# A change to a kernel

A Trainium2 kernel in Tile for eight cores. Each change is traced through the code before it is run; then its result is given, and at the end why.

## The inputs

From the reference program:

~~~python
D_MODEL = 1024
BATCH = 1
SEQ = 1024
DEPTH = 2
N_Q_A = 8
N_KV_A = 2
HEAD_DIM_A = 64
W_A = N_Q_A * HEAD_DIM_A
W_KV_A = N_KV_A * HEAD_DIM_A
WINDOW = 128
BLOCK = 128
N_HEADS_B = 4
HEAD_DIM_B = 128
W_B = N_HEADS_B * HEAD_DIM_B
N_HEADS_C = 4
DK_C = 128
DV_C = 256
WK_C = N_HEADS_C * DK_C
WV_C = N_HEADS_C * DV_C
GATE_RANK = 16
GATE_TEMP = 16.0
N_MEM = 256
N_HEADS_M = 4
HEAD_DIM_M = 128
W_M = N_HEADS_M * HEAD_DIM_M
CHUNK = 16
EPS = 1e-6
MASK_VALUE = -1e30
MIN_GATE = 1e-30
N_EVEN = (DEPTH + 1) // 2
N_ODD = DEPTH // 2
EVEN_SIZES = (W_A, W_KV_A, W_KV_A, W_A, W_B, W_B, W_B, W_B, W_B, W_M, W_M)
ODD_SIZES = (WK_C, WK_C, WV_C, WV_C, GATE_RANK, GATE_RANK, W_M, W_M)
EVEN_IN = sum(EVEN_SIZES)
ODD_IN = sum(ODD_SIZES)
MIX_EVEN = W_A + W_B + W_M
MIX_ODD = WV_C + W_M
kernel_name = "hybrid_bidir_swa_hgrn2_gla_mem"
_drawn_inputs = setup_float32
def setup_float32(seed: int = 0) -> dict:
    key = jax.random.key(0)
    ks = jax.random.split(key, 18)
    nrm = lambda k, shape, scale: jax.random.normal(k, shape, jnp.float32) * scale
    return {
        "x": nrm(ks[0], (BATCH, SEQ, D_MODEL), 1.0),
        "mem": nrm(ks[1], (BATCH, N_MEM, D_MODEL), 1.0),
        "norm_even": 1.0 + nrm(ks[2], (N_EVEN, D_MODEL), 0.02),
        "w_in_even": nrm(ks[3], (N_EVEN, D_MODEL, EVEN_IN), D_MODEL ** -0.5),
        "sink": nrm(ks[4], (N_EVEN, N_Q_A), 0.5),
        "lb_param": nrm(ks[5], (N_EVEN, 2, W_B), 0.5),
        "hgrn_norm": 1.0 + nrm(ks[6], (N_EVEN, W_B), 0.02),
        "w_out_even": nrm(ks[7], (N_EVEN, MIX_EVEN, D_MODEL), MIX_EVEN ** -0.5),
        "norm_odd": 1.0 + nrm(ks[8], (N_ODD, D_MODEL), 0.02),
        "w_in_odd": nrm(ks[9], (N_ODD, D_MODEL, ODD_IN), D_MODEL ** -0.5),
        "w_gate_up": nrm(ks[10], (N_ODD, 2, GATE_RANK, WK_C), GATE_RANK ** -0.5),
        "b_gate": nrm(ks[11], (N_ODD, 2, WK_C), 0.1),
        "gla_norm": 1.0 + nrm(ks[12], (N_ODD, WV_C), 0.02),
        "w_out_odd": nrm(ks[13], (N_ODD, MIX_ODD, D_MODEL), MIX_ODD ** -0.5),
        "mem_norm": 1.0 + nrm(ks[14], (D_MODEL,), 0.02),
        "w_mem_kv": nrm(ks[15], (DEPTH, D_MODEL, 2 * W_M), D_MODEL ** -0.5),
        "final_norm": 1.0 + nrm(ks[16], (D_MODEL,), 0.02),
    }
def setup_float32(seed=0):
    import zlib
    import numpy as np
    out = dict(_drawn_inputs(seed))
    spreads = {}
    factors = {'norm_even': 4.539,
     'sink': 8.0,
     'hgrn_norm': 6.768,
     'norm_odd': 3.461,
     'b_gate': 3.184,
     'gla_norm': 6.894,
     'mem_norm': 8.0,
     'final_norm': 2.858}
    for name, (base, spread) in spreads.items():
        noise = np.random.default_rng([zlib.crc32(name.encode()), seed]).standard_normal(out[name].shape)
        drawn = base * np.exp(spread * noise) if base else spread * noise
        out[name] = __import__('jax').numpy.asarray(drawn.astype(out[name].dtype))
    for name, factor in factors.items():
        out[name] = (out[name] * factor).astype(out[name].dtype)
    return out
def setup_inputs():
    return {k: jnp.asarray(v).astype(jnp.bfloat16) for k, v in setup_float32(0).items()}
~~~

## The kernel

This version passes the check below. Parts that the changes do not touch are left out, as marked.

~~~python
import numpy as np
from concourse import mybir, bass
from concourse.libnrt import (
    TRN2_NUM_CORES_PER_NODE,
    PhysicalAddress,
    get_dma_mask_from_physical,
    logical_to_physical_core_id,
)
from concourse.kernels.custom_comms.operand import DstId, remote_transfer
from concourse.kernels.custom_comms.mesh import tile_mesh_allgather_device
BF = mybir.dt.bfloat16
F32 = mybir.dt.float32
AF = mybir.ActivationFunctionType
ALU = mybir.AluOpType
AX = mybir.AxisListType
G8 = [list(range(8))]
NODE = TRN2_NUM_CORES_PER_NODE
NEG = -1e30
def input_shard_spec():
    return {}
def _phys(node_id_4):
    return [logical_to_physical_core_id(lg, node_id_4, trn_type="TRN2") for lg in range(NODE)]
# ... lines 23 to 25 left out
    for lg, ps in enumerate(phys_of):
        rank = lg % 8
        base = lg - rank
        tg = targets(rank)
# ... lines 30 to 43 left out
class Group:
    def __init__(self, tc, outs, n):
        self.tc, self.outs, self.n = tc, outs, n
        self.cm = tc.collective(replica_groups=G8, shared_outs=outs, sems=n + 1)
        self.cc = self.cm.__enter__()
        self.passed = self.cc.remote_sem_update_broadcast(self.cc.sems[n]).ins
    def send(self, i, targets, src_of, dst_of, engines=16, ns=None, wait=True):
        cc, tc = self.cc, self.tc
        same = _writes(0, targets, engines) == _writes(1, targets, engines)
        for arm in tc.SwitchCoreId([mybir.EngineType.Pool], n=NODE if same else 4 * NODE):
            rank, ws = _writes(arm.node_id_4 & 1, targets, engines)[arm.pa.phys]
            tr = []
            for t, pd, m in ws:
                pa = PhysicalAddress.from_phys(pd)
                tr.append(remote_transfer(
                    dst_ids=[DstId(rid=pa.rid, pnc=pa.pnc)], dma_engine_mask=m,
                    remote_sem=cc.sems[i].sem, src=src_of(rank, t), dst=dst_of(rank, t)))
            cc.remote_dma_fused(tr)
        if wait:
            self.wait(i, engines, ns)
    def wait(self, i, engines, ns=None):
        self.cc.wait_inc(self.cc.sems[i], engines, acquire=[self.outs[i]], expected_ns=ns)
    def gather(self, src, halves, dst_of, ns=None):
        cc, tc = self.cc, self.tc
        phys = [_phys(0), _phys(1)]
        for arm in tc.SwitchCoreId([mybir.EngineType.Pool], n=NODE if phys[0] == phys[1] else 4 * NODE):
# ... lines 70 to 72 left out
            if rank == 0:
                for i, n in ((0, 48), (1, 32), (2, 48)):
                    cc.wait_inc(cc.sems[i], n, acquire=[self.outs[i]], expected_ns=ns)
            else:
                ps, pd = pn[lg], pn[lg - rank]
# ... lines 78 to 80 left out
                for i, sl in [(0, halves[0]), (2, halves[1])] if rank < 4 else [(1, slice(None))]:
                    cc.remote_dma_fused([remote_transfer(
                        dst_ids=[DstId(rid=pa.rid, pnc=pa.pnc)], dma_engine_mask=m,
                        remote_sem=cc.sems[i].sem, src=src[:, sl], dst=dst_of(rank)[:, sl])])
    def close(self, ns=None):
        self.cc.wait_inc(self.cc.sems[self.n], self.passed.remote_sem_inc(), acquire=[self.outs[-1]], expected_ns=ns)
        self.cm.__exit__(None, None, None)
def p2p(tc, outs, targets, src_of, dst_of, engines=16, ns=None):
    g = Group(tc, outs, 1)
    g.send(0, targets, src_of, dst_of, engines, ns)
    g.close()
def _half(r):
    return [r - r % 4 + j for j in range(4)]
def _masks():
    s = np.arange(32)[:, None]
    t = np.arange(32)[None, :]
    out = []
    for l in range(5):
        par = (s >> (l + 1)) == (t >> (l + 1))
        sb, tb = (s >> l) & 1, (t >> l) & 1
        out.append(par & (sb == 0) & (tb == 1))
        out.append(par & (sb == 1) & (tb == 0))
    out += [s == t, np.zeros((32, 32), bool)]
    m = np.stack(out, 1).astype(np.float32)
    return np.tile(m, (4, 1, 1)).reshape(128, 12 * 32)
def kernel(tc, ins, outs):
# ... lines 107 to 111 left out
    DBG = globals().get("DBG")
    def dbg(name, ap):
        if DBG is not None:
            d = nc.dram_tensor("dbg_" + name, list(ap.shape), ap.dtype)
            nc.sync.dma_start(out=d.ap() if hasattr(d, "ap") and callable(d.ap) else d[:], in_=ap)
# ... lines 117 to 133 left out
    with tc.sbuf_pool(name="sb", bufs=1) as sb, tc.sbuf_pool(name="wk", bufs=2) as wk, \
            tc.psum_pool(name="ps", bufs=1) as pp:
        nct = [0]
        def T(shape, dt=BF, pool=sb, **k):
            nct[0] += 1
            return pool.tile(shape, dt, name=f"t{nct[0]}", **k)
        def big():
            return pp.tile([128, 512], F32, name="psbig", tag="big", bufs=4)
        def trp():
            return pp.tile([128, 8, 128], BF, name="pstr", tag="tr", bufs=2)
        dma = nc.sync.dma_start
        mm = nc.tensor.matmul
        V = nc.vector
        ACT = nc.scalar.activation
        P = nc.gpsimd
# ... lines 149 to 161 left out
        def wload(dst, src, off, n):
            dma(out=dst, in_=src[:, bass.ds(off, n)].rearrange("(k p) n -> p k n", p=128))
# ... lines 164 to 199 left out
        glb = T([128, 256])
# ... lines 201 to 230 left out
        def warm(n, cols=512):
            p = big()
            for _ in range(n):
                mm(p[:, 0:cols], lhsT=zt[:, 0:128], rhs=zt[:, 0:cols], start=True, stop=True)
        maskt = cb[:, 512:896].rearrange("p (l t) -> p l t", t=32)
        def rstd(ms, n, rmul=None):
            r = T([128, n], F32)
            v = T([128, n], F32)
            P.tensor_scalar(v[:], ms, 1e-6, None, op0=ALU.add)
            P.tensor_tensor(r[:], v[:], mhalf[:, 0:n], op=ALU.pow)
            if rmul is not None:
                V.tensor_tensor(r[:], r[:], rmul, op=ALU.mult)
            return r
# ... lines 244 to 249 left out
        ET = mybir.EngineType
# ... lines 251 to 258 left out
        def hilo_t(src):
            p = trp()
            for k in range(8):
                nc.tensor.transpose(p[:, k, :], src[:, k * 128:(k + 1) * 128], ident)
            return p
        def act_pr(p, go):
            pr = T([128, 8, 128], F32, wk, tag="pr")
            for k in range(8):
                ACT(pr[:, k], p[:, k], AF.Copy, scale=gcol[:, go + k:go + k + 1])
            return pr
        def hilo(p, go, hi, lo):
            pr = act_pr(p, go)
            ACT(hi, pr[:], AF.Copy)
            return lambda: P.tensor_tensor(lo, pr[:], hi, op=ALU.subtract)
        def sumsq(src, dst):
            junk = T([128, 1024], BF, wk, tag="junk", bufs=1)
            ACT(junk[:], src, AF.Square, scale=1.0 / 32, accum_out=dst)
        def xstat_a(b0, b1):
            V.tensor_scalar(vx[:, b0:b1], ssx[:, b0:b1], 1e-6, None, op0=ALU.add)
            P.tensor_tensor(rx[:, b0:b1], vx[:, b0:b1], mhalf[:, b0:b1], op=ALU.pow)
        def xstat_b(b0, b1):
            for b in range(b0, b1):
                V.tensor_scalar(diag[:, b], ident, rx[:, b:b + 1], None, op0=ALU.mult)
        g8 = gcol[:, 0:8].unsqueeze(2).to_broadcast([128, 8, 128])
        xps = []
        for b in range(4):
            p = trp() if b < 2 else pp.tile([128, 8, 128], BF, name="pstr2", tag="lv", bufs=2)
# ... lines 286 to 294 left out
        def lo_of(b, pr):
            bl = slice(b * 128, (b + 1) * 128)
            P.tensor_tensor(xL[:, :, bl], pr[:], xT[:, :, bl], op=ALU.subtract)
        def v_lo(b):
            pr = T([128, 8, 128], F32, wk, tag="pr")
            V.tensor_tensor(pr[:], xps[b][:], g8, op=ALU.mult)
            lo_of(b, pr)
# ... lines 302 to 304 left out
        def proj_g(pairs, m, n=512, every=2048):
            p = big()
            nl = len(pairs)
            c = 0
            for i, (w, rhs) in enumerate(pairs):
                for k in range(8):
                    mm(p[0:m, 0:n], lhsT=w(k), rhs=rhs(k), start=(i == 0 and k == 0), stop=(i == nl - 1 and k == 7))
                    c += n
                    if c >= every and not (i == nl - 1 and k == 7):
                        c = 0
                        yield
            return p
        def now(gen):
            while True:
                try:
                    next(gen)
                except StopIteration as e:
                    return e.value
        def proj(w, m, rhs, n=512):
            return now(proj_g([(w, rhs)], m, n))
        def rowbc(b0, n, rB):
            p = big()
            mm(p[:, 0:n * 128], lhsT=onesf[:], rhs=diag[:, b0:b0 + n].rearrange("p b t -> p (b t)"), start=True, stop=True)
            ACT(rB, p[:, 0:n * 128], AF.Copy)
        rB = T([128, 640], F32, sb, tag="rB")
        rh = T([128, 5], F32)
        def split(p, n, mul, rb, hi, lo):
            f = T([128, 512], F32, wk, tag="spl")
            V.scalar_tensor_tensor(f[:, 0:n], p[:, 0:n], mul, rb, op0=ALU.mult, op1=ALU.mult)
            ACT(hi, f[:, 0:n], AF.Copy)
            P.tensor_tensor(lo, f[:, 0:n], hi, op=ALU.subtract)
        class Filler:
            def __init__(self, fns):
                def chain():
                    for f in fns:
                        yield from f()
                        yield
                self.it = chain()
            def step(self, n):
                for _ in range(n):
                    if next(self.it, self) is self:
                        return
        class Scan:
            def __init__(self, qraw, Qs, Ks, fs, ksum, dv):
                self.qraw, self.Qs, self.Ks, self.tots, self.ksum, self.dv = qraw, Qs, Ks, fs, ksum, dv
                self.msk = T([128, 11, 4, 32], BF, wk, tag="msk", bufs=1)
                self.lv = {}
                self.pend = None
                self.split, self.kpool, self.late = False, False, []
                self.W = T([128, 2, 16], F32, wk, tag="Wend", bufs=1)
            def small(self, slot, K, Q):
                t = slot // 4
                if t not in self.lv:
                    self.lv[t] = pp.tile([128, 4, 4, 32], F32, name="lv", tag="lv", bufs=2)
                for c in range(4):
                    for b in range(4):
                        o = c * 128 + b * 32
                        mm(self.lv[t][32 * b:32 * b + 32, slot % 4, c, :], lhsT=K[:, o:o + 32], rhs=Q[:, o:o + 32], start=True, stop=True)
                if slot % 4 == 3 or slot == 10:
                    self.pend = (t, 4 if t < 2 else 3)
            def masks(self):
                if self.pend is not None:
                    t, n = self.pend
                    self.pend = None
                    src, eng = self.lv[t], V
                    if self.split and t < 2:
                        src, eng = T([128, 4, 4, 32], BF, wk, tag=f"PTa{t}", bufs=1), P
                        ACT(src[:], self.lv[t][:], AF.Copy)
                    go = lambda: eng.tensor_tensor(self.msk[:, 4 * t:4 * t + n], src[:, 0:n],
                                                   maskt[:, 4 * t:4 * t + n, :].unsqueeze(2).to_broadcast([128, n, 4, 32]), op=ALU.mult)
                    if self.split and t < 2:
                        self.late.append(go)
                    else:
                        go()
            def level(self, l, d):
                s = 1 << l
                n2 = 256 >> l
                K, Q, t = self.Ks[d], self.Qs[d], self.tots[d]
                if l < 5:
                    self.small(2 * l + d, K, Q)
                    if l == 4 and d == 1:
                        self.small(10, self.ksum, self.qraw)
                elif l < 7:
                    if l == 5 and d == 0:
                        self.abig = pp.tile([128, 4, 128], F32, name="abig", tag="lv", bufs=2)
                    abig = self.abig
                    w = 32 if l == 5 else 64
                    for c in range(4):
                        for e in range(0, 128, 2 * w):
                            se, te = (e, e + w) if d == 0 else (e + w, e)
                            mm(abig[se:se + w, c, te:te + w], lhsT=K[:, c * 128 + se:c * 128 + se + w],
                               rhs=Q[:, c * 128 + te:c * 128 + te + w], start=True, stop=True)
                if l == 7:
                    if d == 0:
                        self.p7 = big()
                    for j in range(2):
                        se, te = (2 * j, 2 * j + 1) if d == 0 else (2 * j + 1, 2 * j)
                        mm(self.p7[:, (2 * d + j) * 128:(2 * d + j + 1) * 128], lhsT=K[:, se * 128:se * 128 + 128],
                           rhs=Q[:, te * 128:te * 128 + 128], start=True, stop=True)
                if l == 7 and d == 1:
                    self.A7 = T([128, 4, 128], BF, wk, tag="A7", bufs=1)
                    ACT(self.A7[:].rearrange("p a b -> p (a b)"), self.p7[:], AF.Copy)
                tv = t[:].rearrange("p (n two) -> p n two", two=2)
                nt = T([128, n2], F32, wk, tag=f"tot{l}_{d}", bufs=1)
                (P if l < 4 else V).tensor_tensor(nt[:], tv[:, :, 0], tv[:, :, 1], op=ALU.mult)
                Kv = K[:].rearrange("p (n two s) -> p n two s", two=2, s=s)
                Qv = Q[:].rearrange("p (n two s) -> p n two s", two=2, s=s)
                ke, qe = (0, 1) if d == 0 else (1, 0)
                V.tensor_tensor(Kv[:, :, ke, :], Kv[:, :, ke, :], tv[:, :, 1 - ke].unsqueeze(2).to_broadcast([128, n2, s]), op=ALU.mult)
                V.tensor_tensor(Qv[:, :, qe, :], Qv[:, :, qe, :], tv[:, :, 1 - qe].unsqueeze(2).to_broadcast([128, n2, s]), op=ALU.mult)
                self.tots[d] = nt
            def end_state(self, Vv):
                dv, Ks, tots, W = self.dv, self.Ks, self.tots, self.W
                n = tots[0].shape[1]
                V.tensor_copy(W[:, 0, n - 1:n], tabt[:, 4:5])
                V.tensor_copy(W[:, 1, 0:1], tabt[:, 5:6])
                for j in range(n - 2, -1, -1) if n <= 4 else ():
                    V.tensor_tensor(W[:, 0, j:j + 1], W[:, 0, j + 1:j + 2], tots[0][:, j + 1:j + 2], op=ALU.mult)
                if n > 4:
                    V.tensor_tensor_scan(W[:, 0, n - 2::-1], tots[0][:, n - 1:0:-1], onesf[:, 0:n - 1], tabt[:, 4:5], ALU.mult, ALU.mult)
                V.tensor_tensor_scan(W[:, 1, 1:n], tots[1][:, 0:n - 1], onesf[:, 0:n - 1], tabt[:, 5:6], ALU.mult, ALU.mult)
                Kc = [T([128, 512], BF, wk, tag=f"Kc{d}", bufs=1) for d in range(2)]
                for d in range(2):
                    (P if d and self.kpool else V).tensor_tensor(Kc[d][:].rearrange("p (n s) -> p n s", n=n), Ks[d][:].rearrange("p (n s) -> p n s", n=n),
                                    W[:, d, 0:n].unsqueeze(2).to_broadcast([128, n, 512 // n]), op=ALU.mult)
                yield
                ptr = big()
                for d in range(2):
                    for c in range(4):
                        mm(ptr[:, c * 128:(c + 1) * 128], lhsT=Kc[d][:, c * 128:(c + 1) * 128], rhs=ident, start=(d == 0 and c == 0), stop=(d == 1 and c == 3))
                KT = T([128, 4, 128], BF, wk, tag="KT", bufs=1)
                ACT(KT[:].rearrange("p a b -> p (a b)"), ptr[:], AF.Copy)
                yield
                u = big()
                for c in range(4):
                    mm(u[:, 0:dv], lhsT=KT[:, c, :], rhs=Vv[:, c, :], start=(c == 0), stop=(c == 3))
                snd = T([128, dv], BF, sb, tag="snd")
                ACT(snd[:], u[:, 0:dv], AF.Copy)
                if not hasattr(self, "R"):
                    self.open_remote()
                self.grp.send(0, lambda r: [r ^ 4], lambda r, t: snd[:], lambda r, t: self.R[:], 8, 3000)
                self.grp.close()
            def open_remote(self):
                self.R = T([128, self.dv], BF, sb, tag="R")
                self.grp = Group(tc, [self.R[:]], 1)
            def finish_levels(self):
                Ks, Qs, tots = self.Ks, self.Qs, self.tots
                self.p8 = [big(), big()]
                for d in range(2):
                    for j in range(2):
                        s0, t0 = (j, 256) if d == 0 else (2 + j, 0)
                        mm(self.p8[d][:, j * 256:(j + 1) * 256], lhsT=Ks[d][:, s0 * 128:s0 * 128 + 128], rhs=Qs[d][:, t0:t0 + 256], start=True, stop=True)
                ab = T([128, 2], F32, wk, tag="ab")
                V.tensor_tensor(ab[:, 0:1], tots[0][:, 0:1], tabt[:, 6:7], op=ALU.mult)
                V.tensor_tensor(ab[:, 1:2], tots[1][:, 1:2], tabt[:, 7:8], op=ALU.mult)
                Qc = self.Qc = [T([128, 512], BF, wk, tag=f"Qc{d}", bufs=1) for d in range(2)]
                A7 = self.A7
                A8 = T([128, 8, 128], BF, wk, tag="A8", bufs=1)
                ACT(A8[:, 0:4].rearrange("p a b -> p (a b)"), self.p8[0][:], AF.Copy)
                V.tensor_copy(A8[:, 4:8].rearrange("p a b -> p (a b)"), self.p8[1][:])
                for d, sl, sc in ((0, slice(0, 256), tabt[:, 5:6]), (0, slice(256, 512), ab[:, 0:1]),
                                  (1, slice(0, 256), ab[:, 1:2]), (1, slice(256, 512), tabt[:, 4:5])):
                    V.tensor_scalar(Qc[d][:, sl], Qs[d][:, sl], sc, None, op0=ALU.mult)
                self.off = {(0, 1): A7[:, 0], (2, 3): A7[:, 1], (1, 0): A7[:, 2], (3, 2): A7[:, 3],
                            (0, 2): A8[:, 0], (0, 3): A8[:, 1], (1, 2): A8[:, 2], (1, 3): A8[:, 3],
                            (2, 0): A8[:, 4], (2, 1): A8[:, 5], (3, 0): A8[:, 6], (3, 1): A8[:, 7]}
            def assemble(self):
                abig, msk = self.abig, self.msk
                for sl in range(11):
                    for b in range(4):
                        mm(abig[32 * b:32 * b + 32, :, 32 * b:32 * b + 32], lhsT=ident[:, 32 * b:32 * b + 32],
                           rhs=msk[:, sl], start=(sl == 0), stop=(sl == 10))
                self.A = T([128, 4, 128], BF, wk, tag="Acomb", bufs=1)
                ACT(self.A[:], abig[:], AF.Copy)
            def out_local(self, Vv, nears=(True, False), chunks=(0, 1, 2, 3)):
                dv, per = self.dv, 512 // self.dv
                if nears[0]:
                    self.pt = [big() for _ in range(4 // per)]
                self.po = [self.pt[c // per][:, (c % per) * dv:(c % per + 1) * dv] for c in range(4)]
                for near in nears:
                    for c in chunks:
                        for s in range(4):
                            if (s // 2 == c // 2) == near:
                                mm(self.po[c], lhsT=self.A[:, c, :] if s == c else self.off[(s, c)], rhs=Vv[:, s, :],
                                   start=(near and s % 2 == 0 and c % per == 0), stop=False)
            def out_remote(self, gate_of, mix_of, rscale):
                self.out_remote_mm()
                self.out_remote_norm(gate_of, mix_of, rscale)
            def out_remote_mm(self, chunks=(0, 1, 2, 3)):
                per = 512 // self.dv
                for c in chunks:
                    for d in range(2):
                        mm(self.po[c], lhsT=self.Qc[d][:, c * 128:(c + 1) * 128], rhs=self.R[:], start=False, stop=(d == 1 and c % per == per - 1))
            def out_remote_norm(self, gate_of, mix_of, rscale):
                dv = self.dv
                ss = T([128, 4], F32, wk, tag="ss4")
                for c in range(4):
                    junk = T([128, dv], BF, wk, tag="junk2")
                    ACT(junk[:], self.po[c], AF.Square, scale=dv ** -0.5, accum_out=ss[:, c:c + 1])
                for c0 in (0, 2):
                    r = rstd(ss[:, c0:c0 + 2], 2, None if rscale is None else rscale[:, c0:c0 + 2])
                    for c in (c0, c0 + 1):
                        V.scalar_tensor_tensor(mix_of(c), self.po[c], r[:, c - c0:c - c0 + 1], gate_of(c), op0=ALU.mult, op1=ALU.mult)
        def pv(PTs, Vs, n, gate, mix):
            p = big()
            ni = len(PTs)
            pvw = p[:, 0:ni * n].rearrange("p (i d) -> p i d", i=ni)
            for i in range(ni):
                for j in range(len(PTs[i])):
                    mm(pvw[:, i], lhsT=PTs[i][j], rhs=Vs[i][j], start=(j == 0), stop=(j == len(PTs[i]) - 1))
            yield
            V.tensor_tensor(mix, p[:, 0:ni * n].rearrange("p (i d) -> p i d", i=4), gate, op=ALU.mult)
        class MemAttn:
            SC = 128.0 ** -0.5
            def __init__(self, qs, l):
                self.qs, self.l, self.vm = qs, l, Vm[l]
                self.den = T([128, 4], F32, wk, tag="denm")
                self.PT = [None] * 4
                self.gd = T([128, 4, 128], F32, wk, tag="gdm", bufs=1)
            def scores(self, i2):
                p = big()
                pairs = [(0, 0)] if len(self.qs) == 1 else [(0, 0), (0, 1), (1, 0)]
                for i in range(2):
                    q0 = (i2 * 2 + i) * 128
                    for n, (a, c) in enumerate(pairs):
                        mm(p[:, i * 256:(i + 1) * 256], lhsT=self.qs[a][:, q0:q0 + 128], rhs=KmT[self.l][c][:], start=(n == 0), stop=(n == len(pairs) - 1))
                yield
                mx = T([128, 2], F32, wk, tag="mxm")
                V.reduce_max(mx[:], p[:].rearrange("p (i k) -> p i k", i=2), axis=AX.X)
                nm = T([128, 2], F32, wk, tag="nmm")
                V.tensor_scalar(nm[:], mx[:], -self.SC, None, op0=ALU.mult)
                yield
                Pm = T([128, 2, 256], BF, wk, tag="Pm")
                for i in range(2):
                    ACT(Pm[:, i], p[:, i * 256:(i + 1) * 256], AF.Exp, scale=self.SC, bias=nm[:, i:i + 1], accum_out=self.den[:, i2 * 2 + i:i2 * 2 + i + 1])
                yield
                t = trp()
                for i in range(2):
                    for mb in range(2):
                        nc.tensor.transpose(t[:, i * 2 + mb, :], Pm[:, i, mb * 128:(mb + 1) * 128], ident)
                PT = T([128, 4, 128], BF, wk, tag="PTm")
                ACT(PT[:], t[:, 0:4], AF.Copy)
                for i in range(2):
                    self.PT[i2 * 2 + i] = [PT[:, i * 2], PT[:, i * 2 + 1]]
            def prep(self, rscale, gate):
                rr = T([128, 4], F32, wk, tag="rr")
                V.reciprocal(rr[:], self.den[:])
                if rscale is not None:
                    V.tensor_tensor(rr[:], rr[:], rscale, op=ALU.mult)
                V.tensor_tensor(self.gd[:], gate, rr[:].unsqueeze(2).to_broadcast([128, 4, 128]), op=ALU.mult)
            def finish(self, mix):
                yield from pv(self.PT, [[self.vm[:, 0], self.vm[:, 1]]] * 4, 128, self.gd[:], mix)
# ... lines 557 to 561 left out
        def zmm(d, h):
            sl = slice(h * 256, (h + 1) * 256)
            for k in range(8):
                mm(zp[d][:, sl], lhsT=wZ[:, k, d * 128:(d + 1) * 128], rhs=xT[:, k, sl], start=(k == 0), stop=(k == 7))
# ... lines 566 to 592 left out
        for d in range(2):
            Q = T([128, 512], BF, sb, tag=f"Q{d}")
# ... lines 595 to 615 left out
        def f_iB():
            for i2 in range(2):
                p = big()
                for i in (2 * i2, 2 * i2 + 1):
                    for k in range(8):
                        mm(p[:, (i % 2) * 128:(i % 2) * 128 + 128], lhsT=xT[:, k, i * 128:(i + 1) * 128], rhs=wV[:, k, 64:192], start=(k == 0), stop=(k == 7))
                yield
                for i in (2 * i2, 2 * i2 + 1):
                    ACT(V0[:, i], p[:, (i % 2) * 128:(i % 2) * 128 + 128], AF.Copy, scale=rh[:, i:i + 1])
        def f_halo_stat():
            xstat_b(4, 5)
            rowbc(4, 1, rB[:, 512:640])
            yield
        def f_bias():
            for e in range(2):
                b = T([128, 384])
                V.tensor_scalar(b[:], cb[:, 128:512], tabt[:, e:e + 1], None, op0=ALU.mult)
                ed = T([128, 2, 128])
                V.tensor_scalar(ed[:, 0], b[:, 0:128], tabt[:, 2:3], None, op0=ALU.add)
                V.tensor_scalar(ed[:, 1], b[:, 256:384], tabt[:, 3:4], None, op0=ALU.add)
                biasv.append((b, ed))
            V.tensor_copy(sk[:], sinkb[:])
            yield
        def two(c0):
            w = lambda k: wQ[:, k, c0:c0 + 128]
            return [(w, xr), (w, xl)]
        def f_qA():
            p = yield from proj_g(two(0), 128, 512, 1024)
            split(p, 512, 0.125, rB[:, 0:512], qAh, qAl)
        def f_kA():
            p = yield from proj_g(two(128), 128, 512, 1024)
            split(p, 512, 1.0, rB[:, 0:512], kAh[:, 128:640], kAl[:, 128:640])
        def f_kAh():
            w = lambda k: wQ[:, k, 128:256]
            p = yield from proj_g([(w, lambda k: xT[:, k, 512:640]), (w, lambda k: xL[:, k, 512:640])], 128, 128)
            split(p, 128, 1.0, rB[:, 512:640], kAh[:, 0:128], kAl[:, 0:128])
            P.tensor_copy(kAh[:, 640:768], kAh[:, 0:128])
            P.tensor_copy(kAl[:, 640:768], kAl[:, 0:128])
        def f_vA():
            p = big()
            for i in range(5):
                for k in range(8):
                    mm(p[:, i * 64:(i + 1) * 64], lhsT=xT[:, k, i * 128:(i + 1) * 128], rhs=wV[:, k, 0:64], start=(k == 0), stop=(k == 7))
                if i == 2:
                    yield
            yield
            for i in range(4):
                ACT(Va[:, i + 1], p[:, i * 64:(i + 1) * 64], AF.Copy, scale=rx[:, i:i + 1])
            ACT(Va[:, 0], p[:, 256:320], AF.Copy, scale=rx[:, 4:5])
            ACT(Va[:, 5], p[:, 256:320], AF.Copy, scale=rx[:, 4:5])
        def f_qM():
            p = yield from proj_g(two(256), 128)
            yield
            split(p, 512, 1.0, rB[:, 0:512], qMh[:], qMl)
        ssm = T([128, 2], F32)
        mlo = [None] * 2
        def mem_block(b):
            mlo[b] = hilo(hilo_t(memx[:, b]), 8, mT[:, :, b * 128:(b + 1) * 128], mL[:, :, b * 128:(b + 1) * 128])
        dgm = T([128, 2, 128], F32)
        def mem_stat_a():
            for b in range(2):
                sumsq(memx[:, b], ssm[:, b:b + 1])
        def mem_stat_p():
            v = T([128, 2], F32)
            P.tensor_scalar(v[:], ssm[:], 1e-6, None, op0=ALU.add)
            P.tensor_tensor(rm[:], v[:], mhalf[:, 0:2], op=ALU.pow)
        def mem_stat():
            for b in range(2):
                V.tensor_scalar(dgm[:, b], ident, rm[:, b:b + 1], None, op0=ALU.mult)
        def mem_bc():
            rmB = env["rmB"] = T([128, 256], F32)
            p = big()
            mm(p[:, 0:256], lhsT=onesf[:], rhs=dgm[:].rearrange("p b t -> p (b t)"), start=True, stop=True)
            ACT(rmB[:], p[:, 0:256], AF.Copy)
# ... lines 690 to 701 left out
        def f_vm(l):
            p = big()
            for mb in range(2):
                for k in range(8):
                    mm(p[:, mb * 128:mb * 128 + 128], lhsT=mT[:, k, mb * 128:(mb + 1) * 128], rhs=wvm[:, k, l, :], start=(k == 0), stop=(k == 7))
            yield
            for mb in range(2):
                ACT(Vm[l][:, mb], p[:, mb * 128:mb * 128 + 128], AF.Copy, scale=rm[:, mb:mb + 1])
        def gate_into(dst, p, scale):
            tg = T([128, 384], F32, wk, tag="tg")
            ACT(tg[:], p[:, 0:384], AF.Tanh, scale=scale)
            V.scalar_tensor_tensor(dst, tg[:], 1.0, p[:, 0:384], op0=ALU.add, op1=ALU.mult)
        def f_gate0(i):
            p = big()
            for k in range(8):
                mm(p[:, 0:384], lhsT=xT[:, k, i * 128:(i + 1) * 128], rhs=wG[:, k, :], start=(k == 0), stop=(k == 7))
                if k == 4:
                    yield
            yield
            gate_into(gate0[:, i], p, rh[:, i:i + 1])
        def f_gB():
            P.tensor_tensor(gB[:], gate0[:, :, 128:256], hgb[:].unsqueeze(1).to_broadcast([128, 4, 128]), op=ALU.mult)
            yield
# ... lines 725 to 727 left out
        PTA = [None] * 4
        def f_attn(i):
# ... lines 730 to 765 left out
            PT = T([128, 6, 128], BF, wk, tag=f"PTa{i}", bufs=1)
# ... lines 767 to 787 left out
        fm = Filler([f_qA, f_kA])
        es = Filler([lambda: S0.end_state(V0)])
        for slot in range(16):
# ... lines 791 to 808 left out
            if slot == 11:
                mem_block(0)
            if slot == 13:
                halo_lo()
            if slot == 14:
                S0.assemble()
        S0.finish_levels()
        rowbc(4, 1, rB[:, 512:640])
        fm.step(99)
        mem_bc()
        now(f_bias())
        now(f_kAh())
        now(f_vA())
        mlo[0]()
        wout1 = []
        def wout1_load(j, tg, after=None):
            w = T([128, 4, 1024], BF, sb, tag=tg)
            if after is not None:
                V.tensor_copy(w[0:1, 0, 0:1], after)
            dma(out=w[:], in_=ins["w_out_odd"][0, j * 512:(j + 1) * 512, :].rearrange("(k p) n -> p k n", p=128))
            wout1.append(w)
        wout1_load(0, "xb")
        wout1_load(1, "xL")
        class Exchange:
            def __init__(self, w, ktile, pieces):
                self.w, self.ktile, self.pieces, self.ps = w, ktile, pieces, None
                self.recv = [T([128, 4, len(qs) * 128], BF, sb, tag=f"recv{len(qs)}") for qs in pieces]
                self.grp = Group(tc, [t[:] for t in self.recv], len(pieces))
            def send(self, j, mix, ns, between=None):
                qs = self.pieces[j]
                nq = len(qs)
                recv = self.recv[j]
                snd = T([128, 4, nq * 128], BF, sb, tag=f"send{nq}")
                for h in range(2):
                    if between is not None and h:
                        between()
                    p = trp()
                    for i in (2 * h, 2 * h + 1):
                        for n, q in enumerate(qs):
                            nc.tensor.transpose(p[:, (i % 2) * nq + n, :], mix[:, i, q * 128:(q + 1) * 128], ident)
                    pw = p[:, 0:2 * nq].rearrange("p (i n) t -> p i (n t)", n=nq)
                    if h == 0:
                        ACT(snd[:, 0:2], pw, AF.Copy)
                    else:
                        V.tensor_copy(snd[:, 2:4], pw)
                self.go(j, snd, ns)
            def go(self, j, snd, ns):
                recv = self.recv[j]
                self.grp.send(j, _half, lambda r, t: snd[:, t % 4], lambda r, t: recv[:, r % 4], ns=ns)
            def project(self, j, last, ns=(0, 1)):
                recv, qs = self.recv[j], self.pieces[j]
                if self.ps is None:
                    self.ps = [pp.tile([128, 512], F32, name="pso", tag="lv", bufs=2) for _ in range(2)]
                for n in ns:
                    for c, (a, q) in enumerate(enumerate(qs)):
                        for r in range(4):
                            lm = mm(self.ps[n][:], lhsT=recv[:, r, a * 128:(a + 1) * 128], rhs=self.w(self.ktile(q, r))[:, n * 512:(n + 1) * 512],
                               start=(j == 0 and c == 0 and r == 0), stop=(last and c == len(qs) - 1 and r == 3))
                return lm
        def residual_norm(ps, mul, resid, xnew, gb, dst):
            ss = T([128, 2], F32, wk, tag="rss")
            xg = T([128, 512], F32, wk, tag="pr")
            sls = [slice(0, 512), slice(512, 1024)]
            for n, sl in enumerate(sls):
                res = V.scalar_tensor_tensor(xnew[:, sl], ps[n][:], mul, resid[:, sl], op0=ALU.mult, op1=ALU.add)
                junk = T([128, 512], BF, wk, tag="junk3")
                ACT(junk[:], xnew[:, sl], AF.Square, scale=1.0 / 32, accum_out=ss[:, n:n + 1])
            with tc.issue_after(res.ins):
                V.tensor_tensor(xg[:], xnew[:, sls[0]], gb[:, sls[0]], op=ALU.mult)
            v = T([128, 1], F32, wk, tag="nv")
            V.scalar_tensor_tensor(v[:], ss[:, 0:1], 1e-6, ss[:, 1:2], op0=ALU.add, op1=ALU.add)
            P.tensor_tensor(v[:], v[:], mhalf[:, 0:1], op=ALU.pow)
            ACT(dst[:, 0], xg[:], AF.Copy, scale=v[:, 0:1])
            V.scalar_tensor_tensor(dst[:, 1], xnew[:, sls[1]], v[:, 0:1], gb[:, sls[1]], op0=ALU.mult, op1=ALU.mult)
        A = [f_attn(i) for i in range(4)]
        gq = f_qM()
        M0[0] = MemAttn([qMh, qMl], 0)
        M0s = [M0[0].scores(i) for i in range(2)]
        def drain(g):
            for _ in g:
                pass
        def loc():
            S0.out_local(V0)
            S0.out_remote_mm()
        fo = f_attn_out()
        X = [[lambda: mem_block(1), lambda: mlo[1](), lambda: drain(gq)],
             [lambda: drain(f_gate0(0)), lambda: drain(f_km(0)), lambda: es.step(99)],
             [lambda: drain(f_gate0(1)), lambda: next(M0s[0]), lambda: drain(f_gate0(2)), lambda: next(M0s[0]), lambda: next(M0s[0])],
             [lambda: next(M0s[1]), lambda: next(M0s[1]), lambda: drain(f_gate0(3)), lambda: drain(f_gB()), lambda: next(fo),
              lambda: next(M0s[1]), loc]]
        for i in range(4):
            if i == 3:
                E0 = Exchange(lambda kt: wout0[:, kt], lambda q, r: q * 4 + r, [(0, 1), (2,)])
            next(A[i])
            next(A[i])
# ... lines 904 to 907 left out
        M0[0].prep(rx[:, 0:4], gate0[:, :, 256:384])
        S0.out_remote_norm(lambda c: gB[:, c], lambda c: mix0[:, c, 128:256], rx[:, 0:4])
        drain(A[3])
        now(f_vm(0))
        drain(M0s[0])
        next(fo)
# ... lines 914 to 960 left out
        ET = mybir.EngineType
# ... lines 962 to 968 left out
        pus = [pp.tile([128, 512], F32, name="pus", tag="lv", bufs=2) for _ in range(2)]
        def qk(h):
            for p, c0 in ((pk, 0), (pq, 128)):
                for k in range(4 * h, 4 * h + 4):
                    mm(p[:], lhsT=wZ1[:, k, c0:c0 + 128], rhs=hr(k), start=(k == 0), stop=(k == 7))
# ... lines 974 to 984 left out
        for d in range(2):
            ACT(ab[:, d], ab[:, d], AF.Exp, scale=-1.0 if d == 0 else 1.0, bias=0.0 if d == 0 else gcol[:, 17:18])
            ACT(ab[:, d], ab[:, d], AF.Ln, bias=1.0)
        V.scalar_tensor_tensor(ab[:, 0], pus[0][:], negb[:, 0:1], ab[:, 0], op0=ALU.min, op1=ALU.subtract)
        V.tensor_copy(Ks[0][:], pk[:])
        V.tensor_tensor(ab[:, 1], mn[:], ab[:, 1], op=ALU.subtract)
        for d in range(2):
            ACT(fs[d], ab[:, d], AF.Exp, scale=1.0 / 16.0, bias=negb[:, 2 + d:3 + d])
            V.scalar_tensor_tensor(Qs[d][:], pq[:], 128.0 ** -0.5, fs[d], op0=ALU.mult, op1=ALU.mult)
        ACT(Ks[1][:], pk[:], AF.Copy)
        ACT(ksum[:], pk[:], AF.Copy, scale=2.0)
        ACT(qraw[:], pq[:], AF.Copy, scale=128.0 ** -0.5)
        S1 = Scan(qraw, Qs, Ks, fs, ksum, 256)
        S1.split = S1.kpool = True
        V1 = T([128, 4, 256], BF, sb, tag="gdA")
        gate1 = T([128, 4, 256], BF, sb, tag="gate")
        gC = T([128, 4, 256], BF, sb, tag="rB")
        mix1 = T([128, 4, 256], BF, sb, tag="mix")
        qM1 = T([128, 512], BF, sb, tag="qM")
        def g_v(i2):
            p = big()
            for i in (2 * i2, 2 * i2 + 1):
                for k in range(8):
                    mm(p[:, (i % 2) * 256:(i % 2) * 256 + 256], lhsT=hk(i, k), rhs=wV1[:, k, :], start=(k == 0), stop=(k == 7))
                    if k == 3:
                        yield
                if i % 2 == 0:
                    yield
            ACT(V1[:, 2 * i2:2 * i2 + 2].rearrange("p i d -> p (i d)"), p[:], AF.Copy)
        def g_q():
            p = big()
            for k in range(8):
                mm(p[:], lhsT=wZ1[:, k, 288:416], rhs=hr(k), start=(k == 0), stop=(k == 7))
                if k % 2 and k < 7:
                    yield
            ACT(qM1[:], p[:], AF.Copy)
        def g_gate(i2):
            p = big()
            for i in (2 * i2, 2 * i2 + 1):
                for k in range(8):
                    mm(p[:, (i % 2) * 256:(i % 2) * 256 + 256], lhsT=hk(i, k), rhs=wG1[:, k, 0:256], start=(k == 0), stop=(k == 7))
                    if k == 3:
                        yield
                if i % 2 == 0:
                    yield
            ACT(gate1[:, 2 * i2:2 * i2 + 2].rearrange("p i d -> p (i d)"), p[:], AF.Silu)
            for i in (2 * i2, 2 * i2 + 1) if i2 else ():
                P.tensor_tensor(gC[:, i], gate1[:, i], glb[:], op=ALU.mult)
        SC = 128.0 ** -0.5
        denm = T([128, 4], F32, wk, tag="denm")
        rrm = T([128, 4], F32, wk, tag="rr")
        PTm = [None] * 2
        gMT = T([128, 512], F32, wk, tag="gdm", bufs=1)
        msnd = T([128, 4, 128], BF, sb, tag="send1")
        class Mem:
            def __init__(self):
                self.p, self.P, self.Pn, self.nm = [None] * 2, [None] * 2, [None] * 2, [None] * 2
            def scores(self, i2):
                p = self.p[i2] = big()
                for i in range(2):
                    q0 = (i2 * 2 + i) * 128
                    mm(p[:, i * 256:(i + 1) * 256], lhsT=qM1[:, q0:q0 + 128], rhs=KmT[1][0][:], start=True, stop=True)
            def softmax_v(self, i2):
                p = self.p[i2]
                mx = T([128, 2], F32, wk, tag="mxm")
                V.reduce_max(mx[:], p[:].rearrange("p (i k) -> p i k", i=2), axis=AX.X)
                nm = self.nm[i2] = T([128, 2], F32, wk, tag="nmm")
                V.tensor_scalar(nm[:], mx[:], -SC, None, op0=ALU.mult)
            def softmax_a(self, i2):
                p, nm = self.p[i2], self.nm[i2]
                Pm = self.P[i2] = T([128, 2, 256], F32, wk, tag="spl")
                for i in range(2):
                    ACT(Pm[:, i], p[:, i * 256:(i + 1) * 256], AF.Exp, scale=SC, bias=nm[:, i:i + 1], accum_out=denm[:, i2 * 2 + i:i2 * 2 + i + 1])
            def normalise(self, i2):
                sl = slice(2 * i2, 2 * i2 + 2)
                V.reciprocal(rrm[:, sl], denm[:, sl])
                Pn = self.Pn[i2] = T([128, 2, 256], BF, wk, tag="Pm")
                for i in range(2):
                    V.tensor_scalar(Pn[:, i], self.P[i2][:, i], rrm[:, 2 * i2 + i:2 * i2 + i + 1], 0.5, op0=ALU.mult, op1=ALU.mult)
            def transposes(self, i2):
                t = trp()
                for i in range(2):
                    for mb in range(2):
                        nc.tensor.transpose(t[:, mb * 2 + i, :], self.Pn[i2][:, i, mb * 128:(mb + 1) * 128], ident)
                PTm[i2] = T([128, 4, 128], BF, wk, tag="PTm")
                ACT(PTm[i2][:], t[:, 0:4], AF.Copy)
            def gate_mm(self):
                p = self.pg = big()
                for k in range(8):
                    mm(p[:], lhsT=wG1[:, k, 256:384], rhs=hr(k), start=(k == 0), stop=(k == 7))
            def gate_tanh(self):
                self.tg = T([128, 512], F32, wk, tag="spl")
                ACT(self.tg[:], self.pg[:], AF.Tanh, scale=0.5)
            def gate(self):
                V.scalar_tensor_tensor(gMT[:], self.tg[:], 1.0, self.pg[:], op0=ALU.add, op1=ALU.mult)
            def out_mm(self):
                p = self.po = big()
                for i2 in range(2):
                    for mb in range(2):
                        mm(p[:, i2 * 256:(i2 + 1) * 256], lhsT=Vm[1][:, mb], rhs=PTm[i2][:, 2 * mb:2 * mb + 2].rearrange("p i t -> p (i t)"), start=(mb == 0), stop=(mb == 1))
            def out(self):
                V.tensor_tensor(msnd[:].rearrange("p i t -> p (i t)"), self.po[:], gMT[:], op=ALU.mult)
        M = Mem()
        fm = Filler([lambda: g_v(0), lambda: g_v(1), lambda: g_gate(0), lambda: g_gate(1)])
        es = Filler([lambda: S1.end_state(V1)])
        fm.step(3)
        for slot in range(16):
            S1.masks()
            S1.level(slot // 2, slot % 2)
            if slot == 8:
                S1.open_remote()
            if slot in (9, 11, 12):
                es.step(1)
            if slot == 9:
                for go in S1.late:
                    go()
                for i in (0, 1):
                    P.tensor_tensor(gC[:, i], gate1[:, i], glb[:], op=ALU.mult)
            if slot < 15:
                fm.step(1)
            if slot == 14:
                S1.assemble()
        S1.finish_levels()
        S1.out_local(V1, (True,))
        E1 = Exchange(lambda kt: wout1[kt // 4][:, kt % 4], lambda q, r: (2 * r + q) if q < 2 else 8 + r, [(0, 1), (2,)])
        nc.scalar.preload_act_table_set("exp_and_others")
        for cs in ((0, 1), (2, 3)):
            S1.out_local(V1, (False,), cs)
            S1.out_remote_mm(cs)
        S1.out_remote_norm(lambda c: gC[:, c], lambda c: mix1[:, c], None)
        now(g_q())
        M.scores(0)
        M.softmax_v(0)
        def between():
            M.scores(1)
        E1.send(0, mix1, 3000, between)
        M.softmax_v(1)
        M.softmax_a(0)
        M.softmax_a(1)
        M.gate_mm()
        M.gate_tanh()
        for i2 in range(2):
            M.normalise(i2)
            M.transposes(i2)
        M.gate()
        E1.project(0, False, (0,))
        M.out_mm()
        M.out()
        E1.go(1, msnd, 3000)
        E1.project(0, False, (1,))
        E1.grp.close()
        E1.project(1, True)
        man.__exit__(None, None, None)
        x3 = T([128, 1024], F32, sb, tag="fp")
        yo = T([128, 2, 512], BF, sb, tag="memx")
        residual_norm(E1.ps, 1.0, x2, x3, fnb, yo)
        hv = [slice(0, 512), slice(512, 1024)]
        G2 = Group(tc, [allo[:, 1:4, hv[0]], allo[:, 4:8], allo[:, 1:4, hv[1]]], 3)
        yf = yo[:].rearrange("p n f -> p (n f)")
        G2.gather(yf, hv, lambda q: allo[:, q], ns=3500)
        dma(out=out[0, 0:128, :], in_=yf)
        for q0, q1, sl in ((1, 4, hv[0]), (4, 8, slice(0, 1024)), (1, 4, hv[1])):
            dma(out=out[0, q0 * 128:q1 * 128, sl].rearrange("(r p) f -> p r f", p=128), in_=allo[:, q0:q1, sl])
        G2.close()
~~~

## The check

Each version is built for the chip and then run in the instruction-level simulator with its race detector on. The run must end, and the outputs must be finite and agree with the reference within bounds. A version can fail by a data race, a semaphore race, a deadlock, NaN or inf, wrong values, a read of memory that it has not written, or a refusal by the build. The simulator fills memory that was never written with NaN and refuses most reads of bytes that still belong to an earlier tile. Tile gives a tile its slot at its first write; tiles of one tag take their slots in the order in which the code first writes them, while other ready work may be reordered; a deadlock over slots is found when the kernel is built.

## Change 1, to the kernel above

~~~diff
--- before.py
+++ after.py
@@ -447,13 +447,15 @@
             def open_remote(self):
                 self.R = T([128, self.dv], BF, sb, tag="R")
                 self.grp = Group(tc, [self.R[:]], 1)
-            def finish_levels(self):
+            def finish_levels(self, between=None):
                 Ks, Qs, tots = self.Ks, self.Qs, self.tots
                 self.p8 = [big(), big()]
                 for d in range(2):
                     for j in range(2):
                         s0, t0 = (j, 256) if d == 0 else (2 + j, 0)
                         mm(self.p8[d][:, j * 256:(j + 1) * 256], lhsT=Ks[d][:, s0 * 128:s0 * 128 + 128], rhs=Qs[d][:, t0:t0 + 256], start=True, stop=True)
+                    if between is not None:
+                        between()
                 ab = T([128, 2], F32, wk, tag="ab")
                 V.tensor_tensor(ab[:, 0:1], tots[0][:, 0:1], tabt[:, 6:7], op=ALU.mult)
                 V.tensor_tensor(ab[:, 1:2], tots[1][:, 1:2], tabt[:, 7:8], op=ALU.mult)
@@ -857,13 +859,14 @@
                 self.grp.send(j, _half, lambda r, t: snd[:, t % 4], lambda r, t: recv[:, r % 4], ns=ns)
             def project(self, j, last, ns=(0, 1)):
                 recv, qs = self.recv[j], self.pieces[j]
-                if self.ps is None:
+                first = self.ps is None
+                if first:
                     self.ps = [pp.tile([128, 512], F32, name="pso", tag="lv", bufs=2) for _ in range(2)]
                 for n in ns:
                     for c, (a, q) in enumerate(enumerate(qs)):
                         for r in range(4):
                             lm = mm(self.ps[n][:], lhsT=recv[:, r, a * 128:(a + 1) * 128], rhs=self.w(self.ktile(q, r))[:, n * 512:(n + 1) * 512],
-                               start=(j == 0 and c == 0 and r == 0), stop=(last and c == len(qs) - 1 and r == 3))
+                               start=(first and c == 0 and r == 0), stop=(last and c == len(qs) - 1 and r == 3))
                 return lm
         def residual_norm(ps, mul, resid, xnew, gb, dst):
             ss = T([128, 2], F32, wk, tag="rss")
@@ -1055,12 +1058,12 @@
                 Pm = self.P[i2] = T([128, 2, 256], F32, wk, tag="spl")
                 for i in range(2):
                     ACT(Pm[:, i], p[:, i * 256:(i + 1) * 256], AF.Exp, scale=SC, bias=nm[:, i:i + 1], accum_out=denm[:, i2 * 2 + i:i2 * 2 + i + 1])
-            def normalise(self, i2):
-                sl = slice(2 * i2, 2 * i2 + 2)
-                V.reciprocal(rrm[:, sl], denm[:, sl])
-                Pn = self.Pn[i2] = T([128, 2, 256], BF, wk, tag="Pm")
-                for i in range(2):
-                    V.tensor_scalar(Pn[:, i], self.P[i2][:, i], rrm[:, 2 * i2 + i:2 * i2 + i + 1], 0.5, op0=ALU.mult, op1=ALU.mult)
+            def normalise(self):
+                V.reciprocal(rrm[:], denm[:])
+                for i2 in range(2):
+                    Pn = self.Pn[i2] = T([128, 2, 256], BF, wk, tag="Pm")
+                    for i in range(2):
+                        P.tensor_scalar(Pn[:, i], self.P[i2][:, i], rrm[:, 2 * i2 + i:2 * i2 + i + 1], None, op0=ALU.mult)
             def transposes(self, i2):
                 t = trp()
                 for i in range(2):
@@ -1069,14 +1072,12 @@
                 PTm[i2] = T([128, 4, 128], BF, wk, tag="PTm")
                 ACT(PTm[i2][:], t[:, 0:4], AF.Copy)
             def gate_mm(self):
-                p = self.pg = big()
+                p = big()
                 for k in range(8):
                     mm(p[:], lhsT=wG1[:, k, 256:384], rhs=hr(k), start=(k == 0), stop=(k == 7))
-            def gate_tanh(self):
-                self.tg = T([128, 512], F32, wk, tag="spl")
-                ACT(self.tg[:], self.pg[:], AF.Tanh, scale=0.5)
-            def gate(self):
-                V.scalar_tensor_tensor(gMT[:], self.tg[:], 1.0, self.pg[:], op0=ALU.add, op1=ALU.mult)
+                    if k % 2 and k < 7:
+                        yield
+                ACT(gMT[:], p[:], AF.Silu)
             def out_mm(self):
                 p = self.po = big()
                 for i2 in range(2):
@@ -1085,9 +1086,10 @@
             def out(self):
                 V.tensor_tensor(msnd[:].rearrange("p i t -> p (i t)"), self.po[:], gMT[:], op=ALU.mult)
         M = Mem()
-        fm = Filler([lambda: g_v(0), lambda: g_v(1), lambda: g_gate(0), lambda: g_gate(1)])
+        fm = Filler([g_q, lambda: g_v(0), lambda: g_v(1), lambda: g_gate(0), lambda: g_gate(1)])
+        gm = Filler([M.gate_mm])
         es = Filler([lambda: S1.end_state(V1)])
-        fm.step(3)
+        fm.step(4)
         for slot in range(16):
             S1.masks()
             S1.level(slot // 2, slot % 2)
@@ -1100,40 +1102,33 @@
                     go()
                 for i in (0, 1):
                     P.tensor_tensor(gC[:, i], gate1[:, i], glb[:], op=ALU.mult)
-            if slot < 15:
-                fm.step(1)
+            if slot in (2, 3):
+                M.scores(slot - 2)
+            if slot in (3, 4):
+                M.softmax_v(slot - 3)
+                M.softmax_a(slot - 3)
+            if slot == 6:
+                M.normalise()
+            if slot in (12, 13):
+                M.transposes(slot - 12)
+            fm.step(1)
             if slot == 14:
                 S1.assemble()
-        S1.finish_levels()
+        S1.finish_levels(lambda: gm.step(1))
         S1.out_local(V1, (True,))
         E1 = Exchange(lambda kt: wout1[kt // 4][:, kt % 4], lambda q, r: (2 * r + q) if q < 2 else 8 + r, [(0, 1), (2,)])
-        nc.scalar.preload_act_table_set("exp_and_others")
         for cs in ((0, 1), (2, 3)):
             S1.out_local(V1, (False,), cs)
             S1.out_remote_mm(cs)
         S1.out_remote_norm(lambda c: gC[:, c], lambda c: mix1[:, c], None)
-        now(g_q())
-        M.scores(0)
-        M.softmax_v(0)
-        def between():
-            M.scores(1)
-        E1.send(0, mix1, 3000, between)
-        M.softmax_v(1)
-        M.softmax_a(0)
-        M.softmax_a(1)
-        M.gate_mm()
-        M.gate_tanh()
-        for i2 in range(2):
-            M.normalise(i2)
-            M.transposes(i2)
-        M.gate()
-        E1.project(0, False, (0,))
+        gm.step(99)
         M.out_mm()
         M.out()
         E1.go(1, msnd, 3000)
-        E1.project(0, False, (1,))
+        E1.send(0, mix1, 3000)
+        E1.project(1, False)
         E1.grp.close()
-        E1.project(1, True)
+        E1.project(0, True)
         man.__exit__(None, None, None)
         x3 = T([128, 1024], F32, sb, tag="fp")
         yo = T([128, 2, 512], BF, sb, tag="memx")
~~~

### Trace

1. The diff, in order.
 - `finish_levels` takes `between`, called after each `d` group of `p8` matmuls (PSUM tag `big`).
 - `Exchange.project` ties `start` to `first`, not to `j == 0` (tag `lv`, two `pso` banks).
 - `normalise` covers both `i2` in one call, moves the multiply to the Pool queue and drops the 0.5 (tags `Pm`, `spl`).
 - `gate_mm` becomes a generator ending in a Silu into `gMT`; `gate_tanh` and `gate` go.
 - `fm` gains `g_q` in front, `gm` is new, and `fm.step(3)` becomes `fm.step(4)`.
 - The slot loop gains scores, softmax, normalise and transposes, and `fm.step(1)` runs on all 16 slots.
 - The tail drops the table preload and the late memory attention. It sends piece 1 before piece 0, and projects piece 1 first.

2. `between` in `finish_levels`. The S0 call passes nothing, so it is unchanged. For S1, `gm.step(1)` runs after d=0 and again after d=1. `gate_mm` yields at k=1, 3 and 5, so the first step issues k=0,1, the second k=2,3, and `gm.step(99)` issues k=4..7 and the Silu. Its first matmul has `start=True` in its own `big` bank. No other group uses that bank, so its partial sum is not cleared.

3. Are four `big` banks enough there? First writes run `p7` (slot 14), `p8[0]`, gate p, `p8[1]`, `pt[0]`, `pt[1]`, then `self.po` of `out_mm`. `p7` is released by the `A7` copy in slot 15. `p8[0]`, gate p, `p8[1]` and `pt[0]` fill four banks. `pt[1]` takes the bank released by `ACT(A8[:, 0:4]...)`, which depends only on matmuls already issued. When `out_mm` runs, `p8[1]` has been copied out as well. No cycle.

4. `project` flags. `project(1, False)` comes first: `self.ps is None`, so `first` is True. Its c=0, r=0 matmul starts each of the two banks; the remaining three accumulate. `project(0, True)` then has `first` False, so all 8 matmuls per bank add, and the last (c=1, r=3) stops. The Trainium skill's PSUM page says that the first matmul of a group clears the bits and later ones add; that holds here, one bank per `n`. The weight index `ktile(q, r)` follows `q`, not order, so the sum is right.

5. Exchange order. `go(1, ...)` waits on `sems[1]` for 16 and acquires `outs[1]`; `send(0, ...)` waits on `sems[0]` and acquires `outs[0]`. The two semaphores are separate, so swapping the order mixes no increments. `close` uses the third one. `_writes` is left out and untouched.

6. `normalise` on Pool. Its operands are `self.P[i2]` (F32 SBUF), `rrm` (F32 SBUF) and `Pn` (BF SBUF); no PSUM is touched, so the engine may access them all. The factor: tanh form gave (1+tanh(g/2))·g = 2·silu(g), times 0.5. Silu alone without 0.5 gives the same value. `denm` is written for columns 0,1 in slot 3 and 2,3 in slot 4, before slot 6 reads it. `spl` holds two tiles, `P[0]` and `P[1]`, and the removed `self.tg` was the only third one.

7. Is `qM1` complete before `M.scores(0)` in slot 2? `g_q` yields at k=1, 3, 5. Steps 1 to 3 reach those yields; step 4 issues k=6,7, runs `ACT(qM1[:], p[:], AF.Copy)` and stops at the chain's own `yield`. `fm.step(4)` therefore finishes exactly `g_q`. Closed by that ACT.

8. The budget of `fm` in the loop. `g_v(i2)` yields at i even k=3, after i even, and at i odd k=3; the fourth step runs the ACT and ends at the chain's yield. So each `g_v` and `g_gate` costs 4 steps.
 - Slot s runs step s+1 of these 16, at the end of the slot body.
 - `g_v(0)` ends in slot 3, `g_v(1)` in slot 7, `g_gate(0)` in slot 11, `g_gate(1)` in slot 15.
 - Before the change, three steps were ahead, so `g_gate(0)` (step 12) ended in slot 8.

9. Who reads `V1`? `end_state` uses `Vv` in its third step, in slot 12, since `es` steps in slots 9, 11 and 12. `V1` is complete in slot 7. Closed.

10. Who reads `gate1` first? In slot 9, before that slot's `fm.step(1)`, stands `for i in (0, 1): P.tensor_tensor(gC[:, i], gate1[:, i], glb[:], op=ALU.mult)`. At this point slots 0..8 have run, which is nine steps: 4 for `g_v(0)`, 4 for `g_v(1)`, 1 for `g_gate(0)`. That one step issued the i=0, k=0..3 matmuls into its PSUM bank only.
 The writer, `ACT(gate1[:, 2 * i2:2 * i2 + 2]..., p[:], AF.Silu)` with i2=0, is traced in slot 11, two slots later.

11. Does another line write `gate1[:, 0:2]` before slot 9? The printed lines create `gate1 = T([128, 4, 256], BF, sb, tag="gate")` and write it only in `g_gate`. The omitted sections lie before the creation of the tile, so they cannot write it under this name. Tile derives dependencies in trace order: the Pool read has no earlier writer, and the later Silu is merely ordered behind it. Reordering cannot help, since the write would be held behind the read. The tile has no first write at all when it is read, so its bytes belong to an earlier tile of tag `gate` or to nobody.

12. Does the same hold for the second half? `for i in (2 * i2, 2 * i2 + 1) if i2 else ()` sits after the Silu inside `g_gate(1)`, and runs in slot 15. That half is in order, and `gC` is first needed in `out_remote_norm`, after the loop. Closed.

13. Remaining new places, briefly. `M.transposes(0)` and `(1)` in slots 12 and 13 read `Pn`, written in slot 6, and take the two `tr` banks, each released by an ACT copy. `S1.late` is filled by `masks()` calls for t=0,1, as before. `PTm` has two tiles for two buffers, both consumed by `out_mm` later. `gMT` is written by `gm.step(99)` before `M.out()` reads it.

14. Weighing. One fault: the slot 9 multiply reads `gate1[:, 0]` and `gate1[:, 1]` ahead of their only writer, on every schedule, because the trace order fixes it. It comes from adding `g_q` (4 steps) to the front while raising the head start by only one. A refusal by the builder for a tile without a slot is a lesser possibility; stale finite values from the earlier `gate` tile would not be let through, since such a read is refused. The forecast is a read of memory not yet written for this tile.

Verdict before the run: it reads memory that it has not written, or goes out of bounds (chance of passing: 4 in 100).

### Result

The version read memory that it had not written, or went out of bounds.

~~~text
concourse.bass_interp.WorkerFailure: Worker process crashed during simulation: 1 (exit code 1), 2 (exit code 1), 4 (exit code 1), 5 (exit code 1), 6 (exit code 1), 7 (exit code 1), 8 (exit code 1)
Worker 1 raised RuntimeError: Attempt to read data for sbuf tensor t198_4176 (id: 203) accessed memory that's potentially conflicting with
- t69_397 (line 139, id: 74)
(The other workers' errors are in this exception's `raised`, and on stderr.)
~~~

## Trying a fix

Steps 10 and 11 found it. t198_4176 (id 203) is likely `gate1`, read in slot 9 before its Silu in slot 11; t69_397 (id 74) is an earlier tile. Line 139, T's return, identifies neither. The multiply must follow slot 11; slot 12 keeps the filler order.

~~~diff
--- before.py
+++ after.py
@@ -1101,4 +1101,5 @@
                 for go in S1.late:
                     go()
+            if slot == 12:
                 for i in (0, 1):
                     P.tensor_tensor(gC[:, i], gate1[:, i], glb[:], op=ALU.mult)
~~~

Slot 11 runs filler step 12, which issues the first Silu, so the slot 12 multiply has a writer behind it and `gC` is still complete before `out_remote_norm`. No tile or count is added. The remaining risk is `first` in `project`: if a left-out `E0` call projects one bank at a time, its second bank never gets `start`. Chance of passing: 77 in 100.

The patched version passed the check.

The run confirms that moving the slot 9 multiply to slot 12 suffices in the check; the patched version was not run on a chip. The patch cures the fault, adds no wait beyond the true dependence and keeps all of the change, though the multiply is issued three slots later. Dropping `if i2 else ()` in `g_gate`, together with the multiply loop at slot 9, is another place to mend; with that loop left in, the early read would remain. Only the read of `gate1` moved and the refusal went away, which bears out the try's reading of the message. The forecast's risk about `E0` was a guess at left-out calls; no wrong values showed.

## Why change 1 failed

The deciding rule comes from the message and the check: the simulator refuses most reads of a tile's bytes while they still belong to an earlier tile, this one included. Tile orders accesses as the code traces them, so a later writer cannot serve an earlier read. Before the change, the three-step head start put the first Silu in slot 8, ahead of the slot 9 multiply.

A chip would be harmed too. By the code, the Pool multiply is traced before the writer, so `gC[:, 0:2]` would take older bytes into `mix1` (not run).

The trace in hindsight. The forecast was right. Step 10 decided it, with the step budget of step 8 and the search for another writer in step 11; the counts 16 and 9 and the slots 11 and 8 all recount.

Step 6 is false where it says "the removed `self.tg` was the only third one": `split` also allocates tag `spl`, through `f = T([128, 512], F32, wk, tag="spl")`. Only within `Mem` is it the third. This does not touch the finding.

The result settles step 14's lesser doubt, since the build accepted the kernel and the simulator refused the read. No step named a second fault, and the patched version passed with none showing. Step 5 touches `_writes`, which is left out, but the finding does not rest on it.

To carry over. When work is added at the front of a stepped generator queue, recount the slot in which each later producer finishes, and compare it with every consumer fixed to a slot number.
